# Moving the expert-overflow branch from before the expert loop to after it, with a repeated final normalisation and filler matmuls in its old place

A Trainium2 kernel in Tile, reviewed for correctness before it was run.

## The reference

~~~python
import math
import jax, jax.numpy as jnp
from jax import lax
import numpy as np
D_MODEL = 1024
BATCH = 1
SEQ = 1024
DEPTH = 1
CHUNK = 64
Q_BLOCK = 128
MIX_WIDTH = D_MODEL
HG_WIDTH = MIX_WIDTH // 2
HG_HEADS = 4
HG_DK = HG_WIDTH // HG_HEADS
FOX_WIDTH = MIX_WIDTH - HG_WIDTH
FOX_HEADS = 8
FOX_DH = FOX_WIDTH // FOX_HEADS
IN_COLS = 4 * HG_WIDTH + 3 * FOX_WIDTH + FOX_HEADS
N_EXPERT_GROUPS = 4
EXPERTS_PER_GROUP = 4
N_EXPERTS = N_EXPERT_GROUPS * EXPERTS_PER_GROUP
TOP_K = 2
EXPERT_HIDDEN = D_MODEL // 2
NORM_EPS = 1e-6
NEG_INF = -1e30
kernel_name = "hybrid_hgrn2_fox_hiermoe_block"
def rms_norm(x, gain):
    xf = x.astype(jnp.float32)
    y = xf * lax.rsqrt(jnp.mean(xf * xf, axis=-1, keepdims=True) + NORM_EPS)
    return (y * gain.astype(jnp.float32)).astype(x.dtype)
def hgrn2_mixer(q_raw, f_raw, i_raw, g_raw, lower_bound, norm_gain):
    B, S, _ = q_raw.shape
    nc = S // CHUNK
    f32 = jnp.float32
    q = jax.nn.silu(q_raw.astype(f32))
    lb = lower_bound.astype(f32)
    f = lb + (1.0 - lb) * jax.nn.sigmoid(f_raw.astype(f32))
    log_f = jnp.log(f)
    k = 1.0 - f
    v = i_raw.astype(f32)
    def to_chunks(t):
        return t.reshape(B, nc, CHUNK, HG_HEADS, HG_DK).transpose(1, 0, 3, 2, 4)
    causal = jnp.tril(jnp.ones((CHUNK, CHUNK), dtype=bool))
    def step(state, inp):
        qc, kc, vc, lfc = inp
        b = jnp.cumsum(lfc, axis=2)
        o_inter = jnp.einsum('bhtk,bhkv->bhtv', qc * jnp.exp(b), state)
        diff = b[:, :, :, None, :] - b[:, :, None, :, :]
        decay = jnp.where(causal[:, :, None], jnp.exp(jnp.minimum(diff, 0.0)), 0.0)
        scores = jnp.einsum('bhtk,bhtsk,bhsk->bhts', qc, decay, kc)
        o_intra = jnp.einsum('bhts,bhsv->bhtv', scores, vc)
        b_last = b[:, :, -1:, :]
        new_state = (jnp.exp(b_last[:, :, 0, :])[..., None] * state
                     + jnp.einsum('bhsk,bhsv->bhkv', kc * jnp.exp(b_last - b), vc))
        return new_state, o_inter + o_intra
    s0 = jnp.zeros((B, HG_HEADS, HG_DK, HG_DK), f32)
    _, o = lax.scan(step, s0, (to_chunks(q), to_chunks(k), to_chunks(v), to_chunks(log_f)))
    o = o.transpose(1, 0, 3, 2, 4).reshape(B, S, HG_HEADS, HG_DK)
    o = rms_norm(o, norm_gain)
    o = o.reshape(B, S, HG_WIDTH) * jax.nn.silu(g_raw.astype(f32))
    return o.astype(q_raw.dtype)
def fox_mixer(q_raw, k_raw, v_raw, f_raw, f_bias, norm_gain):
    B, S, _ = q_raw.shape
    f32 = jnp.float32
    def heads(t):
        return t.astype(f32).reshape(B, S, FOX_HEADS, FOX_DH).transpose(0, 2, 1, 3)
    q = heads(q_raw) * (FOX_DH ** -0.5)
    k = heads(k_raw)
    v = heads(v_raw)
    log_f = jax.nn.log_sigmoid(f_raw.astype(f32) + f_bias.astype(f32))
    cum = jnp.cumsum(log_f, axis=1).transpose(0, 2, 1)
    key_pos = jnp.arange(S)
    def block(i):
        start = i * Q_BLOCK
        qb = lax.dynamic_slice_in_dim(q, start, Q_BLOCK, axis=2)
        cb = lax.dynamic_slice_in_dim(cum, start, Q_BLOCK, axis=2)
        logits = jnp.einsum('bhtd,bhsd->bhts', qb, k) + (cb[..., :, None] - cum[..., None, :])
        mask = (start + jnp.arange(Q_BLOCK))[:, None] >= key_pos[None, :]
        logits = jnp.where(mask, logits, NEG_INF)
        p = jax.nn.softmax(logits, axis=-1)
        return jnp.einsum('bhts,bhsd->bhtd', p, v)
    o = lax.map(block, jnp.arange(S // Q_BLOCK))
    o = o.transpose(1, 0, 3, 2, 4).reshape(B, S, FOX_HEADS, FOX_DH)
    o = rms_norm(o, norm_gain)
    return o.reshape(B, S, FOX_WIDTH).astype(q_raw.dtype)
def hier_moe(x, w_group, b_group, w_expert, b_expert, w_gate, w_up, w_down):
    B, S, D = x.shape
    t = x.reshape(-1, D)
    pg = jax.nn.softmax((t @ w_group + b_group).astype(jnp.float32), axis=-1)
    gsel = jnp.argmax(pg, axis=-1)
    pg_sel = jnp.max(pg, axis=-1)
    e_logits = (t @ w_expert + b_expert).astype(jnp.float32).reshape(-1, N_EXPERT_GROUPS, EXPERTS_PER_GROUP)
    e_logits = jnp.take_along_axis(e_logits, gsel[:, None, None], axis=1)[:, 0]
    pe = jax.nn.softmax(e_logits, axis=-1)
    top_p, top_i = lax.top_k(pe, TOP_K)
    top_p = top_p / jnp.sum(top_p, axis=-1, keepdims=True)
    expert_id = gsel[:, None] * EXPERTS_PER_GROUP + top_i
    weights = pg_sel[:, None] * top_p
    gates = jnp.sum(jax.nn.one_hot(expert_id, N_EXPERTS, dtype=jnp.float32) * weights[..., None], axis=1)
    gates = gates.astype(t.dtype)
    y = jnp.zeros_like(t)
    for e in range(N_EXPERTS):
        h = jax.nn.silu(t @ w_gate[e]) * (t @ w_up[e])
        y = y + gates[:, e:e + 1] * (h @ w_down[e])
    return y.reshape(B, S, D)
def setup_inputs(seed: int = 0) -> dict:
    key = jax.random.key(seed)
    ks = jax.random.split(key, 20)
    f32 = jnp.float32
    L, D = DEPTH, D_MODEL
    nrm = lambda k, shape, scale: jax.random.normal(k, shape, f32) * scale
    return {
        "x": jax.random.normal(ks[0], (BATCH, SEQ, D), f32),
        "attn_norm": 1.0 + nrm(ks[1], (L, D), 0.02),
        "w_in": nrm(ks[2], (L, D, IN_COLS), D ** -0.5),
        "hg_lb_logits": nrm(ks[3], (L + 1, HG_WIDTH), 0.5),
        "hg_norm": 1.0 + nrm(ks[4], (L, HG_DK), 0.02),
        "fox_f_bias": nrm(ks[5], (L, FOX_HEADS), 0.1),
        "fox_norm": 1.0 + nrm(ks[6], (L, FOX_DH), 0.02),
        "w_out": nrm(ks[7], (L, MIX_WIDTH, D), MIX_WIDTH ** -0.5),
        "ffn_norm": 1.0 + nrm(ks[8], (L, D), 0.02),
        "w_group": nrm(ks[9], (L, D, N_EXPERT_GROUPS), D ** -0.5),
        "b_group": nrm(ks[10], (L, N_EXPERT_GROUPS), 0.01),
        "w_expert": nrm(ks[11], (L, D, N_EXPERTS), D ** -0.5),
        "b_expert": nrm(ks[12], (L, N_EXPERTS), 0.01),
        "w_gate": nrm(ks[13], (L, N_EXPERTS, D, EXPERT_HIDDEN), D ** -0.5),
        "w_up": nrm(ks[14], (L, N_EXPERTS, D, EXPERT_HIDDEN), D ** -0.5),
        "w_down": nrm(ks[15], (L, N_EXPERTS, EXPERT_HIDDEN, D), EXPERT_HIDDEN ** -0.5),
        "final_norm": 1.0 + nrm(ks[16], (D,), 0.02),
    }
def reference(x, attn_norm, w_in, hg_lb_logits, hg_norm, fox_f_bias, fox_norm, w_out, ffn_norm,
              w_group, b_group, w_expert, b_expert, w_gate, w_up, w_down, final_norm):
    lb_all = jnp.cumsum(jax.nn.softmax(hg_lb_logits.astype(jnp.float32), axis=0), axis=0)
    o0 = 0
    o1 = o0 + HG_WIDTH
    o2 = o1 + HG_WIDTH
    o3 = o2 + HG_WIDTH
    o4 = o3 + HG_WIDTH
    o5 = o4 + FOX_WIDTH
    o6 = o5 + FOX_WIDTH
    o7 = o6 + FOX_WIDTH
    h = x
    for l in range(DEPTH):
        xn = rms_norm(h, attn_norm[l])
        u = xn @ w_in[l]
        o_a = hgrn2_mixer(u[..., o0:o1], u[..., o1:o2], u[..., o2:o3], u[..., o3:o4],
                          lb_all[l], hg_norm[l])
        o_b = fox_mixer(u[..., o4:o5], u[..., o5:o6], u[..., o6:o7], u[..., o7:IN_COLS],
                        fox_f_bias[l], fox_norm[l])
        h = h + jnp.concatenate([o_a, o_b], axis=-1) @ w_out[l]
        h = h + hier_moe(rms_norm(h, ffn_norm[l]), w_group[l], b_group[l], w_expert[l], b_expert[l],
                         w_gate[l], w_up[l], w_down[l])
    return rms_norm(h, final_norm)
_drawn_inputs = setup_inputs
def setup_inputs(seed=0):
    import zlib
    import numpy as np
    out = dict(_drawn_inputs(seed))
    spreads = {}
    factors = {'hg_norm': 4.222,
     'fox_norm': 2.777,
     'ffn_norm': 2.704,
     'b_group': 4.358,
     'b_expert': 7.284,
     'final_norm': 2.861}
    for name, (base, spread) in spreads.items():
        noise = np.random.default_rng([zlib.crc32(name.encode()), seed]).standard_normal(out[name].shape)
        drawn = base * np.exp(spread * noise) if base else spread * noise
        out[name] = __import__('jax').numpy.asarray(drawn.astype(out[name].dtype))
    for name, factor in factors.items():
        out[name] = (out[name] * factor).astype(out[name].dtype)
    return out
~~~

## The kernel before

This version passed the check below.

Parts that the change does not touch are left out, as marked.

~~~python
from contextlib import ExitStack, nullcontext
import concourse.bass as bass
import concourse.tile as tile
from concourse import mybir
from concourse._compat import with_exitstack
F32 = mybir.dt.float32
F32R = mybir.dt.float32r
I32 = mybir.dt.int32
U32 = mybir.dt.uint32
AF = mybir.ActivationFunctionType
OP = mybir.AluOpType
AX = mybir.AxisListType
PSUM = bass.MemoryType.PSUM
DRAM = bass.MemoryType.DRAM
D = 1024
S = 1024
NT = S // 128
KD = D // 128
E = 16
HID = 512
CAP = 192
WCAP = 136
CAPS = (160, 192, 160, 160, 160, 160, 160, 160, 136, 128, 128, 128, 128, 128, 128, 128)
ORDER = (0, 1, 9, 2, 10, 3, 11, 4, 12, 5, 13, 6, 14, 7, 8, 15)
NOV = 16
NSLOT = E * CAP
NROW = NSLOT + NOV * 128
EPS = 1e-6
NU = 16
NWARM = 14
BIG = 1.0e30
NEG = 3.0e38
LEVELS = (1, 2, 4, 8, 16, 32, 64)
C_ID, C_TRI, C_MSK, C_I64, C_TRS, C_EIX, C_GIX, C_TOK, C_LT, C_JJ, C_NOV, C_ONE, C_IOT, C_DML, C_KEY, C_ORD, C_CAP, C_QRT, C_HLF = range(19)
def _consts():
    import numpy as np
    p = np.arange(128)[:, None]
    f = np.arange(128)[None, :]
    parts = [
# ... lines 40 to 47 left out
        np.broadcast_to((np.arange(16)[None, :] < np.arange(16)[:, None]).reshape(1, 256), (128, 256)),
        np.broadcast_to(np.arange(NOV), (128, NOV)),
        np.broadcast_to(128.0 * np.arange(7), (128, 7)),
        np.ones((128, 128)),
        np.broadcast_to(1.0 + np.arange(128), (128, 128)),
        np.concatenate([S + p, S + 128 + p], axis=1),
        np.where(p == 0, 1.0e6, -p),
        np.broadcast_to(np.array(ORDER), (128, 16)),
        np.broadcast_to(np.array([CAPS[r] for r in ORDER]), (128, 16)),
# ... lines 57 to 60 left out
    for q in parts:
        offs.append((o, q.shape[1]))
        o += q.shape[1]
    cf = np.concatenate([np.asarray(q, np.float32) for q in parts], axis=1)
    p, f = p % 64, f[:, :64]
    x = p ^ f
    ci = np.concatenate([((x >= h) & (x < 2 * h) & (f > p)).astype(np.float32) for h in LEVELS[:-1]], axis=1)
    cl = np.zeros((NSLOT + NOV * 128, 2), np.float32)
    cl[:NSLOT, 0] = S + np.arange(NSLOT) % CAP
    cl[NSLOT:, 0] = S + np.arange(NOV * 128) % 128
    return np.ascontiguousarray(cf), np.ascontiguousarray(ci), offs, cl
@with_exitstack
def build(ctx, tc, x, attn_norm, w_in, hg_lb_logits, hg_norm, fox_f_bias, fox_norm, w_out, ffn_norm,
          w_group, b_group, w_expert, b_expert, w_gate, w_up, w_down, final_norm, cf, ci, cl0, out, dbg=None):
    nc = tc.nc
    V, A, G, T = nc.vector, nc.scalar, nc.gpsimd, nc.tensor
# ... lines 77 to 80 left out
    cst = ctx.enter_context(tc.tile_pool(name="cst", bufs=1))
    ps_cm = tc.tile_pool(name="ps", bufs=1, space=PSUM)
    ps = ps_cm.__enter__()
    NB = dict(bk=2, ch=2)
    dr = ctx.enter_context(tc.tile_pool(name="dr", bufs=1, space=DRAM))
    def bank():
        return ps.tile([128, 512], F32, name="bk", tag="bk", bufs=NB["bk"])
    def cbank():
        return ps.tile([128, 512], F32, name="ch", tag="ch", bufs=NB["ch"])
    def hbank():
        return ps.tile([128, 512], F32, name="hc", tag="hc", bufs=1)
    def rbank():
        return ps.tile([128, 512], F32, name="rb", tag="rb", bufs=2)
    def ubank():
        return ps.tile([128, 512], F32, name="ub", tag="ub", bufs=1)
# ... lines 96 to 105 left out
    cft = cst.tile([128, nce], F32, name="cft")
    nc.scalar.dma_start(cft, cf[:, 0:nce])
    cit = cst.tile([128, 6, 64], mybir.dt.uint8, name="cit")
# ... lines 109 to 112 left out
    epsc = cst.tile([128, 1], F32, name="epsc")
    V.memset(epsc, EPS)
    def bc_row(ap, n, name, pool):
        t = pool.tile([128, n], F32, name=name)
        G.dma_start(t, bass.AP(tensor=ap.tensor, offset=ap.offset, ap=[[0, 128], [1, n]]))
        return t
    o_d = dr.tile([S, D], F32, name="o_d")
    g_d = dr.tile([S, 512], F32, name="g_d")
    pa_cm = tc.tile_pool(name="pa", bufs=1)
    pa = pa_cm.__enter__()
    xhi = pa.tile([128, KD, S], F32R, name="xhi")
    xlo = pa.tile([128, KD, S], F32R, name="xlo")
    up_cm = tc.tile_pool(name="u", bufs=1, side="right")
    up = up_cm.__enter__()
    wr_cm = tc.tile_pool(name="wr", bufs=1, side="right")
    wp = wr_cm.__enter__()
    def utile(name):
        return up.tile([128, S], F32, name=name, tag="u", bufs=NU)
    def rtile(name):
        return up.tile([128, S], F32R, name=name, tag="u", bufs=NU)
    def ltile(name):
        return up.tile([128, S], F32, name=name, tag="L", bufs=4)
    def otile(name):
        return up.tile([128, NT, 128], F32, name=name, tag="OS", bufs=1)
    w_in_v = w_in.rearrange("l (k p) c -> p (l k) c", p=128)
    def piece(ks, c0, n, extra=None, raw=None):
        m = ks.stop - ks.start
        raw = wp.tile([128, m, n], F32, name="wraw", tag="wraw", bufs=1) if raw is None else raw
        hi = wp.tile([128, m, n], F32R, name="whi", tag="whi", bufs=3)
        lo = wp.tile([128, m, n], F32R, name="wlo", tag="wlo", bufs=3)
# ... lines 143 to 151 left out
    xst = up.tile([128, NT, 5], F32, name="xst", tag="sg", bufs=2)
# ... lines 153 to 185 left out
    br_bc = cst.tile([128, 24], F32, name="br_bc")
# ... lines 187 to 189 left out
    hgn = cst.tile([128, 1], F32, name="hgn")
    G.dma_start(hgn, hg_norm.rearrange("l k -> k l"))
    G.tensor_scalar(hgn, hgn, 0.5, None, op0=OP.mult)
    fxn = cst.tile([128, 1], F32, name="fxn")
    G.dma_start(fxn[0:64], fox_norm.rearrange("l k -> k l"))
    G.dma_start(fxn[64:128], fox_norm.rearrange("l k -> k l"))
    lbl = cst.tile([128, 2, 4], F32, name="lbl")
# ... lines 197 to 202 left out
    lb = cst.tile([128, 2, 4], F32, name="lb")
    lt = cst.tile([128, 4, 4], F32, name="lt")
# ... lines 205 to 212 left out
    V.tensor_scalar(lb[:, 0], lb[:, 0], 0.5, 0.5, op0=OP.mult, op1=OP.add)
    def mm3(o, l, r, first, last):
        T.matmul(o, l[0], r[0], start=first, stop=False)
        T.matmul(o, l[0], r[1], start=False, stop=False)
# ... lines 217 to 234 left out
    ff = cst.tile([128, 8, NT], F32, name="ff")
    FV, FS = {}, {}
    idr = up.tile([128, 128], F32R, name="idr", tag="idr", bufs=1)
    mskr = up.tile([128, 128], F32R, name="mskr", tag="mskr", bufs=1)
    G.tensor_copy(idr, ident)
    G.tensor_copy(mskr, msk)
    def fox_v(g):
        ts = [rtile("fv") for _ in range(4)]
        for q in range(4):
            FV[4 * g + q] = ts[q].rearrange("p (j c) -> p j c", j=NT)
        def ev(b, i):
            for q in range(4):
                v = FV[4 * g + q][:, i]
# ... lines 248 to 254 left out
    def fox_kq(p):
        ka, kb, qa, qb, ql, qm = (rtile(n) for n in ("ka", "kb", "qa", "qb", "ql", "qm"))
        kl = up.tile([128, S], F32R, name="kl", tag="L", bufs=4)
# ... lines 258 to 276 left out
    cld = dr.tile([64, 128], F32, name="cld")
# ... lines 278 to 304 left out
    LF = {}
    def fox_steps(p):
        Gt, ntot = [], []
        for hh in range(2):
            h = 2 * p + hh
            g_ = up.tile([128, NT, 128], F32, name="Gt", tag="G", bufs=2)
            nc.sync.dma_start(g_.rearrange("p i s -> p (i s)"), cdv[h * S:(h + 1) * S][None, :].to_broadcast([128, S]))
            n_ = up.tile([128, 1], F32, name="ntot", tag="ntot", bufs=4)
# ... lines 313 to 315 left out
        fl = up.tile([128, 5, 8, 2], F32, name="fls", tag="fls", bufs=2)
        OS = otile("OF")
        def row(i, hh):
# ... lines 319 to 324 left out
            L = ltile("Lg")
            mn = up.tile([128, 4], F32, name="mn", tag="mn", bufs=6)
# ... lines 327 to 342 left out
        def attend(I, hh, bU, P0, P1):
            r0, r1 = 2 * I, 2 * I + 1
            for j0 in range(0, r1 + 1, 2):
# ... lines 346 to 355 left out
                ph = up.tile([128, 512], F32R, name="ph", tag="ph", bufs=2)
                pl = up.tile([128, 512], F32R, name="pl", tag="pl", bufs=2)
# ... lines 358 to 379 left out
        def collect(I, bU):
            ut = up.tile([128, 512], F32, name="ut", tag="ut", bufs=1)
# ... lines 382 to 408 left out
    HF, HQ, HK, HV = {}, {}, {}, {}
    def hg_v(p):
        ts = [utile("hv") for _ in range(2)]
        for q in range(2):
            HV[2 * p + q] = ts[q]
        def ev(b, i):
            for q in range(2):
                A.copy(ts[q][:, i * 128:(i + 1) * 128], b[:, q * 128:(q + 1) * 128])
        proj_t(1024 + 256 * p, 256, ev, pc=None if p else HV0)
    def hg_fq(h):
        F, K, Q = utile("hF"), utile("hK"), utile("hQ")
# ... lines 420 to 429 left out
    def hg_core(h):
        Fh, Kh, Qh, VV = HF[h], HK[h], HQ[h], HV[h]
        hgs = up.tile([128, 4, NT], F32, name="hgs", tag="hgs", bufs=2)
        sct = up.tile([128, S], F32, name="sc", tag="sc", bufs=1).rearrange("p (c t) -> p c t", c=NT)
# ... lines 434 to 462 left out
        for half in range(2):
# ... lines 464 to 475 left out
            for c in range(nn):
                cc = half * 4 + c
                s_ = up.tile([128, 128], F32, name="st", tag="st", bufs=4)
# ... lines 479 to 502 left out
    def hg_g(p):
        def ev(b, i):
            z = up.tile([128, 256], F32, name="sg", tag="sg", bufs=2)
# ... lines 506 to 541 left out
    wo_cm = tc.tile_pool(name="wo", bufs=1, reuse_waits="tile")
    wo = wo_cm.__enter__()
    wohi = wo.tile([128, KD, D], F32R, name="wohi")
    wolo = wo.tile([128, KD, D], F32R, name="wolo")
    def prep(k, lim=True):
        with (tc.issue_after(LF['act'].ins) if lim else nullcontext()):
            (A.copy, V.tensor_copy)[k in (9,)](wohi[:, k], raws[k])
        (G, V)[k in (2,5)].tensor_sub(wolo[:, k], raws[k], wohi[:, k].bitcast(F32))
    oa_cm = tc.tile_pool(name="oa", bufs=2, reuse_waits="tile")
    oa = oa_cm.__enter__()
    OT, HE, hp = {}, {}, []
    def front_a(i):
        om = oa.tile([128, D], F32, name="om")
        if i < 1:
            HE[i] = oa.tile([128, D], F32, name="he", bufs=1)
        gm = HE[i][:, 0:512] if i in HE else hp[0].tile([128, 512], F32, name="gm", bufs=1) if hp else ltile("gm")[:, 0:512]
# ... lines 558 to 560 left out
        ohi = oa.tile([128, KD, 128], F32R, name="ohi")
        olo = oa.tile([128, KD, 128], F32R, name="olo")
# ... lines 563 to 572 left out
    HT = {}
    t_d = dr.tile([S + CAP, D], F32, name="t_d")
    h_d = dr.tile([S + CAP, D], F32, name="h_d")
    list_d = dr.tile([NSLOT, 2], F32, name="list_d")
    def front_parts(i):
        ht = HE[i] if i in HE else hp[0].tile([128, D], F32, name="ht", bufs=3)
# ... lines 579 to 635 left out
    ps_cm = tc.tile_pool(name="pt", bufs=1, space=PSUM, reuse_waits="tile")
# ... lines 637 to 640 left out
    ho_cm = tc.tile_pool(name="ho", bufs=1, side="right", reuse_waits="tile")
    ho = ho_cm.__enter__()
    cfl = ho.tile([128, cf.shape[1] - nce], F32, name="cfl")
    nc.scalar.dma_start(cfl, cf[:, nce:])
    trs, ones = C(C_TRS), C(C_ONE)
    rt = ho.tile([128, NT, 6], F32, name="rt")
    si = ho.tile([128, NT, 2], I32, name="si")
    e1a = ho.tile([128, 2, NT, E], F32, name="e1a")
    rks = ho.tile([128, 2, NT], F32, name="rks")
    eid = ho.tile([128, 2, NT], F32, name="eid")
    cum = ho.tile([128, NT + 1, E], F32, name="cum")
    V.memset(cum[:, 0], 0.0)
    mem = ho.tile([128, NT, E], F32, name="mem")
    lg = ho.tile([128, NT, 24], F32, name="lg")
    m8 = ho.tile([128, NT, 8], F32, name="m8")
    t8 = ho.tile([128, NT, 8], F32, name="t8")
    el = ho.tile([128, NT, E], F32, name="el")
    G.memset(el, -NEG)
    tg = ho.tile([128, 2, NT, 2], F32, name="tg")
    V.tensor_copy(tg[:, :, :, 0], C(C_TOK)[:, None, :].to_broadcast([128, 2, NT]))
    r3 = ho.tile([128, NT, 6], F32, name="r3")
    V.memset(r3[:, :, 1:2], -1.0)
    V.tensor_copy(r3[:, :, 0], C(C_TOK))
    pq = ho.tile([128, NT, 10], F32, name="pq")
    NW = 6
    we_cm = tc.tile_pool(name="we", bufs=1, side="right", reuse_waits="tile")
    we = we_cm.__enter__()
    WT = [we.tile([128, 4096], F32, name=f"we{j}") for j in range(3)]
# ... lines 669 to 679 left out
    with tc.tile_pool(name="op", bufs=2, side="right", reuse_waits="tile") as op:
        wrt = op.tile([128, KD, 24], F32, name="wrt", bufs=1)
# ... lines 682 to 684 left out
        fnp = op.tile([128, KD], F32, name="fnp", bufs=1)
        nc.scalar.dma_start(fnp, ffn_norm.rearrange("l (k p) -> p (l k)", p=128), allow_slow_non_contiguous=True)
        V.tensor_mul(wrt, wrt, fnp[:, :, None].to_broadcast([128, KD, 24]))
        fn_bc = op.tile([128, D], F32, name="fn_bc", bufs=1)
        nc.scalar.dma_start(fn_bc, bass.AP(tensor=ffn_norm.tensor, offset=ffn_norm.offset, ap=[[0, 128], [1, D]]))
        scat = []
        zt = op.tile([128, D], F32, name="zt", tag="tt")
# ... lines 692 to 706 left out
        def back(i):
            tt = op.tile([128, D], F32, name="tt")
# ... lines 709 to 713 left out
            else:
                t7 = op.tile([128, D], F32, name="t7", tag="ht", bufs=3)
# ... lines 716 to 726 left out
            tT = op.tile([128, KD, 128], F32, name="tT")
# ... lines 728 to 742 left out
            ix = op.tile([128, 2, 8], U32, name="ix")
            V.max_index(ix[:, 0], m8[:, i], lg[:, i, 0:8])
            sel = op.tile([128, E], I32, name="sel")
# ... lines 746 to 758 left out
            oh = op.tile([128, 128], F32, name="oh")
# ... lines 760 to 764 left out
            rk = op.tile([128, 2, E], F32, name="rk")
            V.tensor_mul(rk, b[:, None, 0:E].to_broadcast([128, 2, E]), e1a[:, :, i])
            V.tensor_reduce(rks[:, :, i], rk, axis=AX.X, op=OP.add)
            sl = op.tile([128, 2, 2], F32, name="sl")
# ... lines 769 to 796 left out
    x0 = ho.tile([128, 4], F32, name="x0")
    i0 = ho.tile([128, 2], I32, name="i0")
# ... lines 799 to 809 left out
    qe = ho.tile([E, 3, E], F32, name="qe")
    qc = ho.tile([E, 8], F32, name="qc")
    perm = ho.tile([E, E], F32, name="perm")
# ... lines 813 to 824 left out
    ov = ho.tile([E, n7], F32, name="ov")
    V.tensor_scalar(ov, C(C_NOV)[0:E], qc[:, 4:5], None, op0=OP.is_lt)
    V.tensor_reduce(qc[:, 5:6], ov, axis=AX.X, op=OP.add)
    T.matmul(b[0:1, 32:33], qc[:, 5:6], ones[0:E, 0:1], start=True, stop=True)
    T.matmul(b[0:1, 48:48 + E], C(C_TOK)[0:E, 0:1], perm, start=True, stop=True)
    tvi = ho.tile([1, 1], I32, name="tvi")
    V.tensor_copy(tvi, b[0:1, 32:33])
    ordi = ho.tile([1, E], I32, name="ordi")
    last_v = V.tensor_copy(ordi, b[0:1, 48:48 + E])
    with tc.tile_pool(name="me", bufs=2, side="right", reuse_waits="tile") as me:
        WT += [me.tile([128, 4096], F32, name=f"wm{j}", bufs=1) for j in range(3, NW)]
        gathered = []
        def gather(rows, part=None):
            xg = []
            if part:
                rows = rows[0:1]
            for r, (m, idx, gt) in enumerate(rows):
                g_ = me.tile([m, D], F32, name=f"xg{r}", bufs=2 - r)
                gathered.append(G.indirect_dma_start(out=g_, out_offset=None, in_=t_d,
                                                     in_offset=bass.IndirectOffsetOnAxis(ap=idx, axis=0)))
                xg.append(g_)
            if part:
                g_ = me.tile([128, 8 * part[2]], F32, name="xgr", bufs=1)
                gathered.append(G.indirect_dma_start(out=g_, out_offset=None, in_=t_d.rearrange("s (g c) -> (s g) c", g=128 // part[2]),
                                                     in_offset=bass.IndirectOffsetOnAxis(ap=part[0], axis=0)))
                xg.append(g_)
            return xg
        la = me.tile([128, 2, E], I32, name="la", bufs=1)
        lga = me.tile([128, 2, E], F32, name="lga", bufs=1)
        ria = me.tile([128, E], I32, name="ria", bufs=1)
        r4 = me.tile([32, 4, 32], F32, name="r4", tag="sg")
        V.tensor_copy(r4, ident[0:32, None, 0:32].to_broadcast([32, 4, 32]))
        b = cbank()
        for j in (2, 3):
            T.matmul(b[:, 0:1], r4.rearrange("p g r -> p (g r)"), x0[0:32, j:j + 1], start=j == 2, stop=j == 3)
        ri0 = me.tile([128, 1], I32, name="ri0", bufs=1)
        V.scalar_tensor_tensor(ri0, b[:, 0:1], 4.0, C(C_QRT), op0=OP.mult, op1=OP.add)
        rga = me.tile([64, E], F32, name="rga", bufs=1)
        ri1 = me.tile([128, 1], I32, name="ri1", bufs=1)
        def part_of(e):
# ... lines 865 to 868 left out
            return ria[:, e:e + 1] if e else ri0, rga[:, e:e + 1], 32
        def rows_of(e):
            ix = [i0[:, r:r + 1] if e == 0 else la[:, r, e:e + 1] for r in range(2)]
            n1 = CAPS[ORDER[e]] - 128
            return [(128, ix[0], lga[:, 0, e:e + 1])] + ([(n1, ix[1][0:n1], lga[0:n1, 1, e:e + 1])] if n1 else [])
        xg = gather(rows_of(0), part_of(0))
        with tc.issue_after(gathered[-1].ins):
            enlist(NT - 1)
        ready = [None, None]
        fnc = me.tile([1, 1], F32, name="fnc", bufs=1)
        def xprep(rows, xg):
            n = sum(m for m, _, _ in rows)
            xT = me.tile([128, KD, WCAP], F32, name="xT", tag="xT", bufs=3)
            for q, (k0, k1) in enumerate(((0, 3), (3, 6), (6, 8))):
                b = bank()
                for k in range(k0, k1):
                    o = (k - k0) * n
                    for g_, (m, _, _) in zip(xg, rows):
                        T.transpose(b[:, o:o + m], g_[:, k * 128:(k + 1) * 128], ident[0:m, 0:m])
                        o += m
# ... lines 889 to 891 left out
        def expert(W, rows, xT, last=None, mid=None, res=None):
            wg, wu = W[0:2]
            n = sum(m for m, _, _ in rows)
            hT = me.tile([128, 4, WCAP], F32, name="hT", tag="hT", bufs=4)
            for m in range(0, 4, 2):
                bg, bu = cbank(), cbank()
                for b, wt in ((bg, wg), (bu, wu)):
                    for mm in range(2):
# ... lines 900 to 902 left out
                sg = me.tile([128, 2 * WCAP], F32, name="sg")
                A.activation(sg[:, :2 * n], bg[:, :2 * n], AF.Silu)
                hm = V.tensor_mul(hT[:, m:m + 2, 0:n], sg[:, :2 * n].rearrange("p (m n) -> p m n", m=2),
                             bu[:, :2 * n].rearrange("p (m n) -> p m n", m=2))
            wd = W[2]
            if last:
                (m, idx, gt), = rows
                by = (cbank(), cbank())
                for q in range(4):
                    for c in range(2):
                        T.matmul(by[c][0:m], hT[:, q, 0:m], wd[:, q, c * 512:c * 512 + 512], start=q == 0, stop=q == 3)
                final(me.tile([m, D], F32, name="y0", bufs=1), m, idx, [z[0:m] for z in by], gt, last[0])
                return
            yT = me.tile([128, KD, WCAP], F32, name="yT", bufs=1)
            for k0, k1 in ((0, 3), (3, 6), (6, 8)):
                b = cbank()
                for k in range(k0, k1):
                    for q in range(4):
# ... lines 921 to 923 left out
            if mid:
                next(mid)
                xT = xprep(rows_of(E - 1), nx)
            o = 0
            puts, ys = [], []
            for r, (m, idx, gt) in enumerate(rows):
                y = me.tile([m, D], F32, name=f"y{r}", bufs=1)
                ys.append(y)
                for g in range(2):
                    b = bank()
                    for k in range(4):
                        T.transpose(b[0:m, k * 128:(k + 1) * 128], yT[:, 4 * g + k, o:o + m], ident)
                    if res:
                        cs = slice(g * 512, g * 512 + 512)
                        ev = V.scalar_tensor_tensor(y[:, cs], b[0:m], gt, res[r][:, cs], op0=OP.mult, op1=OP.add)
                    elif g:
                        V.tensor_scalar(y[:, 512:1024], b[0:m], gt, None, op0=OP.mult)
                    else:
                        ev = A.activation(y[:, 0:512], b[0:m], AF.Copy, scale=gt)
                puts.append(G.indirect_dma_start(out=h_d, out_offset=bass.IndirectOffsetOnAxis(ap=idx, axis=0),
                                                 in_=y, in_offset=None, **({} if res else dict(compute_op=OP.add))))
                o += m
            if mid:
                mid.send(ev)
            if len(puts) == 2:
                tc.declare_no_dep(puts[1].ins, puts[0].ins, reason="distinct rows")
            if res:
                final_rows(rows, ys, W[0])
            return xT
        def split(src, j):
            hi, lo = (me.tile([128] + list(src.shape[1:]), F32R, name=n_, bufs=4) for n_ in ("wh", "wl"))
            with tc.issue_after(ready[0].ins) if ready[0] else nullcontext():
                A.copy(hi, src)
            with tc.issue_after(ready[1].ins) if ready[1] else nullcontext():
                (G if j % 3 == 2 else V).tensor_sub(lo, src, hi.bitcast(F32))
            return hi, lo
        def expert_t(W, rows, xg, part=None, pre=None):
            wg, wu, wd = W
            m, idx, gt = rows[0]
            xh, xl = (me.tile([128, KD, 128], F32R, name=n_, tag="xT", bufs=3) for n_ in ("xh", "xl"))
            for g in range(2):
# ... lines 965 to 978 left out
            if part:
# ... lines 980 to 985 left out
                xr = me.tile([128, nj, 128], F32, name="xr", tag="sg")
                V.tensor_copy(xr, b[:, 0:cw].rearrange("p (j c) -> p j c", j=nj))
            h = me.tile([128, 512], F32, name="h", tag="hT", bufs=4)
            A.activation(h, bg, AF.Silu)
            hh, hl = (me.tile([128, 512], F32R, name=n_, tag="hT", bufs=4) for n_ in ("hh", "hl"))
# ... lines 991 to 998 left out
            for g in range(2):
                gs = slice(g * 256, g * 256 + 256)
                for p in range(2):
                    hi, lo = split(wu[:, 4 * p:4 * p + 4, gs], 2 * g + p)
                    for k in range(4 * p, 4 * p + 4):
                        if g and k == 6:
                            tr = turn(0)
                        with tc.issue_after(tr.ins) if g and k >= 6 else nullcontext():
                            mm3(bu[g][:, 0:256], (xh[:, k], xl[:, k]), (hi[:, k % 4], lo[:, k % 4]), k == 0, k == KD - 1)
                hm = V.tensor_mul(h[:, gs], h[:, gs], bu[g][:, 0:256])
            if part:
                br = cbank()
                for k in range(KD):
                    for i, (wt, c) in enumerate([(wt, c) for wt in (wu, wg) for c in range(0, HID, cw)]):
                        T.matmul(br[w * i:w * i + w, 0:cw], xr[:, k % nj, (k // nj) * w:(k // nj) * w + w],
                                 wt[:, k, c:c + cw], start=k == 0, stop=k == KD - 1)
                    if k == 1:
                        turn(1)
                sr = me.tile([64, cw], F32, name="sr", tag="sg")
                A.activation(sr, br[64:128, 0:cw], AF.Silu)
                V.scalar_tensor_tensor(sr, sr, part[1], br[0:64, 0:cw], op0=OP.mult, op1=OP.mult)
            by = (cbank(), cbank())
            for q in range(4):
                hi, lo = split(wd[:, q], q)
                qs = slice(q * 128, q * 128 + 128)
                for c in range(2):
                    cs = slice(c * 512, c * 512 + 512)
                    mm3(by[c], (hh[:, qs], hl[:, qs]), (hi[:, cs], lo[:, cs]), q == 0, q == 3)
                if q:
                    continue
                if not part:
                    turn(1)
                else:
# ... lines 1032 to 1034 left out
                    hr = me.tile([128, nj, 64], F32, name="hr", tag="sg")
                    V.tensor_copy(hr, b[:, 0:nj * 64].rearrange("p (j c) -> p j c", j=nj))
            if part:
                br = cbank()
                for q in range(4):
                    for i in range(ng):
                        T.matmul(br[w * i:w * i + w, 0:cw], hr[:, q % nj, (q // nj) * w:(q // nj) * w + w],
                                 wd[:, q, i * cw:i * cw + cw], start=q == 0, stop=q == 3)
                yr = me.tile([128, cw], F32, name="yr", tag="sg")
                V.tensor_copy(yr, br[:, 0:cw])
            y = me.tile([128, D], F32, name="y0", bufs=1)
            A.activation(y[:, 0:512], by[0], AF.Copy, scale=gt)
            V.tensor_scalar(y[:, 512:1024], by[1], gt, None, op0=OP.mult)
            p0 = G.indirect_dma_start(out=h_d, out_offset=bass.IndirectOffsetOnAxis(ap=idx, axis=0),
                                      in_=y, in_offset=None, compute_op=OP.add)
            if part:
                with tc.issue_after(p0.ins):
                    fence = G.memset(fnc, 0.0)
                with tc.issue_after(fence.ins):
                    p1 = G.indirect_dma_start(out=h_d.rearrange("s (g c) -> (s g) c", g=ng),
                                              out_offset=bass.IndirectOffsetOnAxis(ap=part[0], axis=0),
                                              in_=yr, in_offset=None, compute_op=OP.add)
                tc.declare_no_dep(p1.ins, p0.ins, reason="distinct rows")
        tov = nc.values_load(tvi, min_val=0, max_val=NOV)
        with tc.If(tov > 0):
            olist = dr.tile([NOV * 128, 2], F32, name="olist")
            G.dma_start(olist, cl0[NSLOT:NSLOT + NOV * 128])
            dg = me.tile([E, 2, E], F32, name="dg", bufs=1)
            V.tensor_scalar(dg[:, 0], e16, qc[:, 5:6], None, op0=OP.mult)
            V.tensor_scalar(dg[:, 1], e16, qc[:, 3:4], None, op0=OP.mult)
            b = cbank()
            T.matmul(b[:, 0:2 * E], ones[0:E, :], dg.rearrange("e a b -> e (a b)"), start=True, stop=True)
            ntl = me.tile([128, 4, E], F32, name="ntl", bufs=1)
            V.tensor_copy(ntl[:, 0], b[:, 0:E])
            V.tensor_copy(ntl[:, 3], b[:, E:2 * E])
            lt2 = me.tile([128, E, E], F32, name="lt2", tag="sg")
            V.tensor_mul(lt2, C(C_LT).rearrange("p (a b) -> p a b", a=E), ntl[:, None, 0].to_broadcast([128, E, E]))
            V.tensor_reduce(ntl[:, 1], lt2, axis=AX.X, op=OP.add)
            V.tensor_add(ntl[:, 2], ntl[:, 1], ntl[:, 0])
            V.tensor_tensor(lt2, ntl[:, None, 2].to_broadcast([128, NOV, E]), C(C_JJ)[:, :, None].to_broadcast([128, NOV, E]), op=OP.is_le)
            oi = me.tile([128, NOV], F32, name="oi", bufs=1)
            V.tensor_reduce(oi, lt2, axis=AX.X, op=OP.add)
            V.tensor_scalar(oi, oi, float(E - 1), None, op0=OP.min)
            oii = me.tile([128, NOV], I32, name="oii", bufs=1)
            V.tensor_copy(oii, oi)
            t1 = me.tile([128, 2 * NT, E], F32, name="t1", tag="sg")
            cp = me.tile([128, 2, NT], F32, name="cp", bufs=1)
            V.tensor_mul(t1, e1a.rearrange("p c i e -> p (c i) e"), ntl[:, 3:4].to_broadcast([128, 2 * NT, E]))
            V.tensor_reduce(cp.rearrange("p c i -> p (c i)"), t1, axis=AX.X, op=OP.add)
            V.tensor_mul(t1, e1a.rearrange("p c i e -> p (c i) e"), ntl[:, 1:2].to_broadcast([128, 2 * NT, E]))
            od = me.tile([128, 2, 2, NT], F32, name="od", bufs=1)
            V.tensor_reduce(od[:, 0].rearrange("p c i -> p (c i)"), t1, axis=AX.X, op=OP.add)
            V.tensor_sub(cp, rks, cp)
            V.scalar_tensor_tensor(od[:, 0], od[:, 0], 128.0, cp, op0=OP.mult, op1=OP.add)
            V.tensor_scalar(od[:, 1], cp, 0.0, 1.0e6, op0=OP.is_lt, op1=OP.mult)
            V.tensor_add(od[:, 1], od[:, 1], od[:, 0])
            oix = me.tile([128, 2, NT], I32, name="oix", bufs=1)
            V.tensor_copy(oix, od[:, 1])
            for i in range(NT):
                for c in range(2):
                    G.indirect_dma_start(
                        out=olist, out_offset=bass.IndirectOffsetOnAxis(ap=oix[:, c, i:i + 1], axis=0),
                        in_=tg[:, c, i], in_offset=None, bounds_check=NOV * 128 - 1, oob_is_err=False)
            with tc.For_i(0, tov) as j:
                ev = nc.values_load(oii[0:1, bass.ds(j, 1)], min_val=0, max_val=E - 1)
                lj = me.tile([128, 2], F32, name="lj")
                nc.sync.dma_start(lj, olist[bass.ds(j * 128, 128), :])
                li = me.tile([128, 1], I32, name="li")
                V.tensor_copy(li, lj[:, 0:1])
                W = []
                for q, w_ in enumerate((w_gate, w_up, w_down)):
                    src = w_[0, bass.ds(ev, 1)].rearrange("a (k p) c -> p (a k) c", p=128)
                    t = WT[3 + q].rearrange("p (k c) -> p k c", c=src.shape[2])
                    nc.sync.dma_start(t, src)
                    W.append(t)
                rows = [(128, li, lj[:, 1:2])]
                expert(W, rows, xprep(rows, gather(rows)))
        ready[:] = [None, last_v]
        G.tensor_copy(WT[3][0:1, 0:1], xg[0][0:1, 0:1])
        wload(3)
        xg1 = []
        def pre():
            lr = me.tile([E, 2 * CAP], F32, name="lr", bufs=1)
            nc.scalar.dma_start(lr, list_d.rearrange("(e r) o -> e (r o)", e=E))
            lv = lr.rearrange("e (r o) -> e r o", o=2)
            b = cbank()
            for o in range(2):
                T.matmul(b[:, o * E:(o + 1) * E], lv[:, 0:128, o], perm, start=True, stop=True)
                T.matmul(b[0:CAP - 128, (2 + o) * E:(3 + o) * E], lv[:, 128:CAP, o], perm, start=True, stop=True)
            V.tensor_copy(la[:, 0], b[:, 0:E])
            V.tensor_copy(la[0:CAP - 128, 1], b[0:CAP - 128, 2 * E:3 * E])
            V.tensor_copy(lga[:, 0], b[:, E:2 * E])
            V.tensor_copy(lga[0:CAP - 128, 1], b[0:CAP - 128, 3 * E:4 * E])
            l4 = me.tile([E, 3, 128], F32, name="l4", tag="sg")
            lo3 = lv.rearrange("e r o -> e o r")
            V.tensor_copy(l4[:, 0:2].rearrange("e o (g r) -> e o g r", g=4), lo3[:, :, None, 128:160].to_broadcast([E, 2, 4, 32]))
            V.tensor_copy(l4[:, 2].rearrange("e (g r) -> e g r", g=2), lo3[:, 0, None, 128:192].to_broadcast([E, 2, 64]))
            b = cbank()
            T.matmul(b[:, 0:E], l4[:, 0], perm, start=True, stop=True)
            T.matmul(b[0:64, E:2 * E], l4[:, 1, 0:64], perm, start=True, stop=True)
            T.matmul(b[:, 2 * E:2 * E + 1], l4[:, 2], perm[:, 1:2], start=True, stop=True)
            V.scalar_tensor_tensor(ri1, b[:, 2 * E:2 * E + 1], 2.0, C(C_HLF), op0=OP.mult, op1=OP.add)
            V.tensor_scalar(ria, b[:, 0:E], 4.0, C(C_QRT), op0=OP.mult, op1=OP.add)
            V.tensor_copy(rga, b[0:64, E:2 * E])
            xg1.extend(gather(rows_of(1), part_of(1)))
            for j in range(4, NW):
                G.tensor_copy(WT[j][0:1, 0:1], xg1[-1][0:1, 0:1])
                wload(j)
        gn_bc = me.tile([128, D], F32, name="gn_bc", bufs=1)
        nc.scalar.dma_start(gn_bc, bass.AP(tensor=final_norm.tensor, offset=final_norm.offset, ap=[[0, 128], [1, D]]))
        def final(ys, m, idx, by, gt, hx):
            z = WT[(3 * E - 4) % NW][0:m, 0:D]
            q = me.tile([128, 5], F32, name="qz", bufs=1)[0:m]
            jk = me.tile([128, D], F32, name="zf", bufs=1)
            tc.keep_in_program_order(A.activation(q[:, 4:5], epsc[0:m], AF.Sqrt))
            for c in range(2):
                cs = slice(c * 512, c * 512 + 512)
                V.scalar_tensor_tensor(ys[:, cs], by[c], gt, hx[:, cs], op0=OP.mult, op1=OP.add)
                A.activation(jk[0:m, cs], ys[:, cs], AF.Square, accum_out=q[:, c:c + 1])
                (G, V)[c].tensor_mul(z[:, cs], ys[:, cs], gn_bc[0:m, cs])
# ... lines 1155 to 1158 left out
            V.tensor_scalar(z[:, 512:D], z[:, 512:D], q[:, 2:3], None, op0=OP.mult)
            return G.indirect_dma_start(out=out2, out_offset=bass.IndirectOffsetOnAxis(ap=idx, axis=0), in_=z, in_offset=None,
                                        bounds_check=S - 1, oob_is_err=False)
        def final_all():
            q = me.tile([128, 5, NT], F32, name="qa", bufs=1)
            ys = []
            for i in range(NT):
                y = me.tile([128, D], F32, name="yf", tag=("wh", "wl")[i // 4], bufs=4)
                nc.sync.dma_start(y, h_d[i * 128:(i + 1) * 128, :])
                ys.append(y)
            ev = yield
            for g in range(0, NT, 2):
                for i in range(g, g + 2):
                    z = me.tile([128, D], F32, name="zf", bufs=1)
# ... lines 1173 to 1176 left out
                for i in range(g, g + 2):
                    V.scalar_tensor_tensor(ys[i], ys[i], q[:, 2, i:i + 1], gn_bc, op0=OP.mult, op1=OP.mult)
                    nc.sync.dma_start(out2[i * 128:(i + 1) * 128, :], ys[i])
            yield
        def final_rows(rows, ys, wt):
            puts = []
            zs = wt.rearrange("p k c -> p (k c)")
            for r, (m, idx, gt) in enumerate(rows):
                y, z = ys[r], zs[0:m, r * D:(r + 1) * D]
                q = me.tile([128, 5], F32, name="qf")[0:m]
# ... lines 1187 to 1189 left out
                V.scalar_tensor_tensor(z, y, q[:, 2:3], gn_bc[0:m], op0=OP.mult, op1=OP.mult)
                puts.append(G.indirect_dma_start(out=out2, out_offset=bass.IndirectOffsetOnAxis(ap=idx, axis=0), in_=z,
                                                 in_offset=None, bounds_check=S - 1, oob_is_err=False))
            if len(puts) == 2:
                tc.declare_no_dep(puts[1].ins, puts[0].ins, reason="distinct rows")
        def held(e):
            hs = []
            for r, (m, idx, gt) in enumerate(rows_of(e)):
                hx = me.tile([m, D], F32, name=f"xg{r}", bufs=2 - r)
                G.indirect_dma_start(out=hx, out_offset=None, in_=h_d,
                                     in_offset=bass.IndirectOffsetOnAxis(ap=idx, axis=0))
                hs.append(hx)
            return hs
        for e in range(E):
            last = None
            if e == E - 1:
                last = held(e)
            nx = xg1 if e == 0 else gather(rows_of(e + 1), part_of(e + 1)) if e + 1 < E else None
            W = [loaded.get(3 * e + q) for q in range(3)]
            if e == 0:
                expert_t(W, rows_of(e), xg, part=part_of(e), pre=pre)
            else:
                ft = final_all() if e == E - 2 else None
                if e < E - 2 and (part_of(e) or len(rows_of(e)) == 1):
                    expert_t(W, rows_of(e), xg, part_of(e))
                else:
                    xT = xT if last else xprep(rows_of(e), xg)
                    xT = expert(W, rows_of(e), xT, last, ft, held(e) if ft else None)
            xg = nx
            for q in range(3):
                if 3 * e + NW + q < 3 * E:
                    wload(3 * e + NW + q)
    we_cm.__exit__(None, None, None)
    ps_cm.__exit__(None, None, None)
    ho_cm.__exit__(None, None, None)
_INS = ["x", "attn_norm", "w_in", "hg_lb_logits", "hg_norm", "fox_f_bias", "fox_norm", "w_out", "ffn_norm",
        "w_group", "b_group", "w_expert", "b_expert", "w_gate", "w_up", "w_down", "final_norm"]
def kernel(**inputs):
    import numpy as np
    import concourse.bacc as bacc
    from concourse.bass_utils import run_bass_kernel_spmd
    nc = bacc.Bacc("TRN2", target_bir_lowering=False, num_devices=1)
    arrays, args = {}, []
    cf, ci, _, cl = _consts()
    for name, a in [(n, inputs[n]) for n in _INS] + [("cf", cf), ("ci", ci), ("cl", cl)]:
        a = np.ascontiguousarray(a)
        arrays[f"in_{name}_dram"] = a
        args.append(nc.dram_tensor(f"in_{name}_dram", a.shape, mybir.dt.from_np(a.dtype), kind="ExternalInput").ap())
    args.append(nc.dram_tensor("out_0_dram", (1, S, D), F32, kind="ExternalOutput").ap())
    with tile.TileContext(nc, schedule_with_timeline_sim=True) as tc:
        build(tc, *args)
    r = run_bass_kernel_spmd(nc, [arrays], core_ids=[0])
    return r.results[0]["out_0_dram"]
~~~

## The change

The rarely taken overflow branch stood between routing and the first expert and split the schedule there. The change places it after all sixteen experts, so the common path from routing into the experts becomes one stretch of schedulable code. The overflow count is loaded into registers after expert 1, and a short run of filler matmuls keeps TensorE busy in the gap. If overflow tiles exist, the branch stores the last expert's rows to `h_d`, adds the overflow contributions, and normalises and writes every row again.

~~~diff
--- before.py
+++ after.py
@@ -27,8 +27,9 @@
 NROW = NSLOT + NOV * 128
 EPS = 1e-6
 NU = 16
 NWARM = 14
+NGAP = 12
 BIG = 1.0e30
 NEG = 3.0e38
 LEVELS = (1, 2, 4, 8, 16, 32, 64)
 C_ID, C_TRI, C_MSK, C_I64, C_TRS, C_EIX, C_GIX, C_TOK, C_LT, C_JJ, C_NOV, C_ONE, C_IOT, C_DML, C_KEY, C_ORD, C_CAP, C_QRT, C_HLF = range(19)
@@ -874,8 +875,9 @@
         xg = gather(rows_of(0), part_of(0))
         with tc.issue_after(gathered[-1].ins):
             enlist(NT - 1)
         ready = [None, None]
+        yl = []
         fnc = me.tile([1, 1], F32, name="fnc", bufs=1)
         def xprep(rows, xg):
             n = sum(m for m, _, _ in rows)
             xT = me.tile([128, KD, WCAP], F32, name="xT", tag="xT", bufs=3)
@@ -910,9 +912,10 @@
                 by = (cbank(), cbank())
                 for q in range(4):
                     for c in range(2):
                         T.matmul(by[c][0:m], hT[:, q, 0:m], wd[:, q, c * 512:c * 512 + 512], start=q == 0, stop=q == 3)
-                final(me.tile([m, D], F32, name="y0", bufs=1), m, idx, [z[0:m] for z in by], gt, last[0])
+                yl.append(me.tile([m, D], F32, name="y0", bufs=1))
+                final(yl[0], m, idx, [z[0:m] for z in by], gt, last[0])
                 return
             yT = me.tile([128, KD, WCAP], F32, name="yT", bufs=1)
             for k0, k1 in ((0, 3), (3, 6), (6, 8)):
                 b = cbank()
@@ -1054,62 +1057,12 @@
                     p1 = G.indirect_dma_start(out=h_d.rearrange("s (g c) -> (s g) c", g=ng),
                                               out_offset=bass.IndirectOffsetOnAxis(ap=part[0], axis=0),
                                               in_=yr, in_offset=None, compute_op=OP.add)
                 tc.declare_no_dep(p1.ins, p0.ins, reason="distinct rows")
-        tov = nc.values_load(tvi, min_val=0, max_val=NOV)
-        with tc.If(tov > 0):
-            olist = dr.tile([NOV * 128, 2], F32, name="olist")
-            G.dma_start(olist, cl0[NSLOT:NSLOT + NOV * 128])
-            dg = me.tile([E, 2, E], F32, name="dg", bufs=1)
-            V.tensor_scalar(dg[:, 0], e16, qc[:, 5:6], None, op0=OP.mult)
-            V.tensor_scalar(dg[:, 1], e16, qc[:, 3:4], None, op0=OP.mult)
-            b = cbank()
-            T.matmul(b[:, 0:2 * E], ones[0:E, :], dg.rearrange("e a b -> e (a b)"), start=True, stop=True)
-            ntl = me.tile([128, 4, E], F32, name="ntl", bufs=1)
-            V.tensor_copy(ntl[:, 0], b[:, 0:E])
-            V.tensor_copy(ntl[:, 3], b[:, E:2 * E])
-            lt2 = me.tile([128, E, E], F32, name="lt2", tag="sg")
-            V.tensor_mul(lt2, C(C_LT).rearrange("p (a b) -> p a b", a=E), ntl[:, None, 0].to_broadcast([128, E, E]))
-            V.tensor_reduce(ntl[:, 1], lt2, axis=AX.X, op=OP.add)
-            V.tensor_add(ntl[:, 2], ntl[:, 1], ntl[:, 0])
-            V.tensor_tensor(lt2, ntl[:, None, 2].to_broadcast([128, NOV, E]), C(C_JJ)[:, :, None].to_broadcast([128, NOV, E]), op=OP.is_le)
-            oi = me.tile([128, NOV], F32, name="oi", bufs=1)
-            V.tensor_reduce(oi, lt2, axis=AX.X, op=OP.add)
-            V.tensor_scalar(oi, oi, float(E - 1), None, op0=OP.min)
-            oii = me.tile([128, NOV], I32, name="oii", bufs=1)
-            V.tensor_copy(oii, oi)
-            t1 = me.tile([128, 2 * NT, E], F32, name="t1", tag="sg")
-            cp = me.tile([128, 2, NT], F32, name="cp", bufs=1)
-            V.tensor_mul(t1, e1a.rearrange("p c i e -> p (c i) e"), ntl[:, 3:4].to_broadcast([128, 2 * NT, E]))
-            V.tensor_reduce(cp.rearrange("p c i -> p (c i)"), t1, axis=AX.X, op=OP.add)
-            V.tensor_mul(t1, e1a.rearrange("p c i e -> p (c i) e"), ntl[:, 1:2].to_broadcast([128, 2 * NT, E]))
-            od = me.tile([128, 2, 2, NT], F32, name="od", bufs=1)
-            V.tensor_reduce(od[:, 0].rearrange("p c i -> p (c i)"), t1, axis=AX.X, op=OP.add)
-            V.tensor_sub(cp, rks, cp)
-            V.scalar_tensor_tensor(od[:, 0], od[:, 0], 128.0, cp, op0=OP.mult, op1=OP.add)
-            V.tensor_scalar(od[:, 1], cp, 0.0, 1.0e6, op0=OP.is_lt, op1=OP.mult)
-            V.tensor_add(od[:, 1], od[:, 1], od[:, 0])
-            oix = me.tile([128, 2, NT], I32, name="oix", bufs=1)
-            V.tensor_copy(oix, od[:, 1])
-            for i in range(NT):
-                for c in range(2):
-                    G.indirect_dma_start(
-                        out=olist, out_offset=bass.IndirectOffsetOnAxis(ap=oix[:, c, i:i + 1], axis=0),
-                        in_=tg[:, c, i], in_offset=None, bounds_check=NOV * 128 - 1, oob_is_err=False)
-            with tc.For_i(0, tov) as j:
-                ev = nc.values_load(oii[0:1, bass.ds(j, 1)], min_val=0, max_val=E - 1)
-                lj = me.tile([128, 2], F32, name="lj")
-                nc.sync.dma_start(lj, olist[bass.ds(j * 128, 128), :])
-                li = me.tile([128, 1], I32, name="li")
-                V.tensor_copy(li, lj[:, 0:1])
-                W = []
-                for q, w_ in enumerate((w_gate, w_up, w_down)):
-                    src = w_[0, bass.ds(ev, 1)].rearrange("a (k p) c -> p (a k) c", p=128)
-                    t = WT[3 + q].rearrange("p (k c) -> p k c", c=src.shape[2])
-                    nc.sync.dma_start(t, src)
-                    W.append(t)
-                rows = [(128, li, lj[:, 1:2])]
-                expert(W, rows, xprep(rows, gather(rows)))
+        b = cbank()
+        with tc.issue_after(last_v.ins):
+            for _ in range(NGAP):
+                T.matmul(b[:, 0:128], ones, ones, start=True, stop=True)
         ready[:] = [None, last_v]
         G.tensor_copy(WT[3][0:1, 0:1], xg[0][0:1, 0:1])
         wload(3)
         xg1 = []
@@ -1214,12 +1167,72 @@
                     expert_t(W, rows_of(e), xg, part_of(e))
                 else:
                     xT = xT if last else xprep(rows_of(e), xg)
                     xT = expert(W, rows_of(e), xT, last, ft, held(e) if ft else None)
+                if e == 1:
+                    tov = nc.values_load(tvi, min_val=0, max_val=NOV)
             xg = nx
             for q in range(3):
                 if 3 * e + NW + q < 3 * E:
                     wload(3 * e + NW + q)
+        with tc.If(tov > 0):
+            (m, idx, _), = rows_of(E - 1)
+            G.indirect_dma_start(out=h_d, out_offset=bass.IndirectOffsetOnAxis(ap=idx, axis=0), in_=yl[0], in_offset=None)
+            olist = dr.tile([NOV * 128, 2], F32, name="olist")
+            G.dma_start(olist, cl0[NSLOT:NSLOT + NOV * 128])
+            dg = me.tile([E, 2, E], F32, name="dg", bufs=1)
+            V.tensor_scalar(dg[:, 0], e16, qc[:, 5:6], None, op0=OP.mult)
+            V.tensor_scalar(dg[:, 1], e16, qc[:, 3:4], None, op0=OP.mult)
+            b = cbank()
+            T.matmul(b[:, 0:2 * E], ones[0:E, :], dg.rearrange("e a b -> e (a b)"), start=True, stop=True)
+            ntl = me.tile([128, 4, E], F32, name="ntl", bufs=1)
+            V.tensor_copy(ntl[:, 0], b[:, 0:E])
+            V.tensor_copy(ntl[:, 3], b[:, E:2 * E])
+            lt2 = me.tile([128, E, E], F32, name="lt2", tag="sg")
+            V.tensor_mul(lt2, C(C_LT).rearrange("p (a b) -> p a b", a=E), ntl[:, None, 0].to_broadcast([128, E, E]))
+            V.tensor_reduce(ntl[:, 1], lt2, axis=AX.X, op=OP.add)
+            V.tensor_add(ntl[:, 2], ntl[:, 1], ntl[:, 0])
+            V.tensor_tensor(lt2, ntl[:, None, 2].to_broadcast([128, NOV, E]), C(C_JJ)[:, :, None].to_broadcast([128, NOV, E]), op=OP.is_le)
+            oi = me.tile([128, NOV], F32, name="oi", bufs=1)
+            V.tensor_reduce(oi, lt2, axis=AX.X, op=OP.add)
+            V.tensor_scalar(oi, oi, float(E - 1), None, op0=OP.min)
+            oii = me.tile([128, NOV], I32, name="oii", bufs=1)
+            V.tensor_copy(oii, oi)
+            t1 = me.tile([128, 2 * NT, E], F32, name="t1", tag="sg")
+            cp = me.tile([128, 2, NT], F32, name="cp", bufs=1)
+            V.tensor_mul(t1, e1a.rearrange("p c i e -> p (c i) e"), ntl[:, 3:4].to_broadcast([128, 2 * NT, E]))
+            V.tensor_reduce(cp.rearrange("p c i -> p (c i)"), t1, axis=AX.X, op=OP.add)
+            V.tensor_mul(t1, e1a.rearrange("p c i e -> p (c i) e"), ntl[:, 1:2].to_broadcast([128, 2 * NT, E]))
+            od = me.tile([128, 2, 2, NT], F32, name="od", bufs=1)
+            V.tensor_reduce(od[:, 0].rearrange("p c i -> p (c i)"), t1, axis=AX.X, op=OP.add)
+            V.tensor_sub(cp, rks, cp)
+            V.scalar_tensor_tensor(od[:, 0], od[:, 0], 128.0, cp, op0=OP.mult, op1=OP.add)
+            V.tensor_scalar(od[:, 1], cp, 0.0, 1.0e6, op0=OP.is_lt, op1=OP.mult)
+            V.tensor_add(od[:, 1], od[:, 1], od[:, 0])
+            oix = me.tile([128, 2, NT], I32, name="oix", bufs=1)
+            V.tensor_copy(oix, od[:, 1])
+            for i in range(NT):
+                for c in range(2):
+                    G.indirect_dma_start(
+                        out=olist, out_offset=bass.IndirectOffsetOnAxis(ap=oix[:, c, i:i + 1], axis=0),
+                        in_=tg[:, c, i], in_offset=None, bounds_check=NOV * 128 - 1, oob_is_err=False)
+            with tc.For_i(0, tov) as j:
+                ev = nc.values_load(oii[0:1, bass.ds(j, 1)], min_val=0, max_val=E - 1)
+                lj = me.tile([128, 2], F32, name="lj")
+                nc.sync.dma_start(lj, olist[bass.ds(j * 128, 128), :])
+                li = me.tile([128, 1], I32, name="li")
+                V.tensor_copy(li, lj[:, 0:1])
+                W = []
+                for q, w_ in enumerate((w_gate, w_up, w_down)):
+                    src = w_[0, bass.ds(ev, 1)].rearrange("a (k p) c -> p (a k) c", p=128)
+                    t = WT[3 + q].rearrange("p (k c) -> p k c", c=src.shape[2])
+                    nc.sync.dma_start(t, src)
+                    W.append(t)
+                rows = [(128, li, lj[:, 1:2])]
+                expert(W, rows, xprep(rows, gather(rows)))
+            fa = final_all()
+            next(fa)
+            next(fa)
     we_cm.__exit__(None, None, None)
     ps_cm.__exit__(None, None, None)
     ho_cm.__exit__(None, None, None)
 _INS = ["x", "attn_norm", "w_in", "hg_lb_logits", "hg_norm", "fox_f_bias", "fox_norm", "w_out", "ffn_norm",
~~~

## The check

The check is the build for the chip, then a run in the instruction-level simulator with its race detector on. The run must end, and the outputs must be finite and agree with the reference within bounds. The ways it can end:

A. it passes
B. a data race: two accesses to the same memory (SBUF, PSUM or DRAM) that nothing orders, a PSUM bank conflict among them
C. a semaphore race: a wait that different increments can meet, or an increment or clear that is not ordered with a wait and can change what the wait sees
D. deadlock or hang: instructions wait on each other for ever, whether the build finds the cycle, the simulator stops, or the run times out
E. NaN or inf turns up in an output or on the way
F. wrong values: finite, but they differ from the reference by more than the check allows
G. a read of memory that was never written or still holds another tile's data, or an access out of bounds
H. the build refuses the kernel: no space, an operand or instruction that the hardware rules do not allow, or a check of the builder such as low-precision accumulation
I. the chip stops the program with an error

## The review, before the run

**State of `h_d` when the branch starts.** This is the main semantic risk, because the last two experts no longer only add.
- Experts 0 to 13 scatter-add into `h_d`.
- Expert 14 runs with `res`, so it writes `h + contribution` as a plain store.
- Expert 15 goes through `final`, which writes only `out2`. Its full rows exist only in tile `y0`.
- The new line `G.indirect_dma_start(out=h_d, ..., in_=yl[0], ...)` supplies the missing store.
- `final` writes `ys` once and then only reads it; squares go to `jk` and scaled rows to `z`. So `yl[0]` still holds unnormalised rows.
- Its `hx` comes from `held(15)`, traced after expert 14's put, so a token in both experts keeps both contributions.

After that store `h_d` is complete. The overflow adds follow, and `final_all` rewrites all 1024 rows.

**Indices.** `CAPS[ORDER[15]]` is 128, so `n1` is 0 and the unpacking `(m, idx, _), = rows_of(E - 1)` gets exactly one entry. Padding indices are `S + r % CAP`, distinct within an expert and inside the `S + CAP` rows of `h_d`. The store therefore needs no bounds check.

**Lifetime of `y0`.** The tag has one slot. The next `y0` tile is in the overflow loop's `expert`, after the scatter of `yl[0]` in program order, so its first write waits for that DMA.

**Weights.** Expert 15 uses load numbers 45 to 47, which are `WT[3..5]`. The overflow loop overwrites those same tiles, ordered by tracked write-after-read. `final` puts `z` in `WT[44 % 6] = WT[2]`, outside that set.

**Routing data read late.** `e1a`, `rks`, `tg`, `qc` and `tvi` live in `ho`, which exits at the end. No line shown of the expert loop writes them. `t_d` is unchanged by the experts.

**Slots and space.** No new SBUF tag appears. `qa`, `zf`, `wh` and `wl` are allocated again after their earlier users have finished. Loop tiles now inherit used slots, but the old branch already did this through `sg` and `ch`.

**Filler matmuls.** There are twelve matmuls of 128 columns, each with `start=True`, into one `cbank()` tile that nothing reads. The operands are the 128×128 `ones`. `last_v` is a VectorE instruction, and `issue_after` adds edges only on that engine. The block may therefore not delay these matmuls as its author hoped. That costs timing only, and the bank is released after the last matmul.

**Register value.** `tov` is loaded at `e == 1`, after `tvi` is written, and consumed by `tc.If` and `tc.For_i` after the loop. Both are reached on every build, since the Python loop always passes `e == 1`.

**Lost block boundary.** Without the branch, routing and expert instructions share one schedule. Ordering now rests on tracked tile and DRAM dependencies. `declare_no_dep` is used only for pairs with distinct rows, and those are unchanged. `WT[3]` is first written by the GpSimd copy and then by `wload(3)`, in tracked order. No cycle shows: the filler bank and `ready[1] = last_v` both point backwards in the program.

**Output writes.** The second `final_all` writes `out2` after the earlier row scatters. The first pass already relied on this tracking in the opposite direction.

**Numerics.** With no overflow, the same arithmetic runs in the same order per row.

**Least trusted place.** `final_all` contains `ev = yield`. Expert 14 resumes it with `mid.send(ev)`, whereas the new branch calls `next(fa)` twice, so `ev` is `None` there. The four omitted lines after the `zf` tile may use `ev`. An unguarded `ev.ins` would stop the build while tracing, whatever `tov` is at run time. The kernel guards optional anchors elsewhere with `if ... else nullcontext()`, and the two bare `next` calls look chosen with that protocol in view. The lines shown cannot settle it.

The second doubt is the rescheduled single block: slot order and races without the old boundary.

A 0.76, B 0.04, C 0.02, D 0.04, E 0.01, F 0.03, G 0.02, H 0.07, I 0.01

Forecast: A.

## The result

The version deadlocked.

~~~text
DeadlockException: Deadlock detected!
Tile y0_11513 (needed by I-11347, BassTileLoopBlock from kernel.py::1218) is waiting for a slot of tag 'y0' (without tag= or offset=, a tile's tag is its name) of pool 'me' (bufs=1); all of that tag's slots are held by y0_11244.
If the tiles on a line above must be live at the same time, raise bufs= for their tag or give some of them another tag.
  line 1252, in kernel: with tile.TileContext(nc, schedule_with_timeline_sim=True) as tc:
~~~

## The repair

A later version passed the same check. Against the failing version:

~~~diff
--- before.py
+++ after.py
@@ -907,19 +907,19 @@
                 hm = V.tensor_mul(hT[:, m:m + 2, 0:n], sg[:, :2 * n].rearrange("p (m n) -> p m n", m=2),
                              bu[:, :2 * n].rearrange("p (m n) -> p m n", m=2))
             wd = W[2]
             if last:
                 (m, idx, gt), = rows
                 by = (cbank(), cbank())
                 for q in range(4):
                     for c in range(2):
                         T.matmul(by[c][0:m], hT[:, q, 0:m], wd[:, q, c * 512:c * 512 + 512], start=q == 0, stop=q == 3)
-                yl.append(me.tile([m, D], F32, name="y0", bufs=1))
+                yl.append(WT[(3 * E - 3) % NW][0:m, 0:D])
                 final(yl[0], m, idx, [z[0:m] for z in by], gt, last[0])
                 return
             yT = me.tile([128, KD, WCAP], F32, name="yT", bufs=1)
             for k0, k1 in ((0, 3), (3, 6), (6, 8)):
                 b = cbank()
                 for k in range(k0, k1):
                     for q in range(4):
                         T.matmul(b[:, (k - k0) * n:(k - k0 + 1) * n], wd[:, q, k * 128:(k + 1) * 128], hT[:, q, 0:n],
                                  start=q == 0, stop=q == 3)
~~~

## Why

**The two tiles.** The tag `y0` of pool `me` has `bufs=1`. In code order the holder comes first. When the Python loop reaches expert 15, `expert` runs with `last` set and executes `yl.append(me.tile([m, D], F32, name="y0", bufs=1))`. That is the last `y0` tile made before the branch.

The waiter comes later, inside `with tc.If(tov > 0):`. The overflow loop calls `expert(W, rows, xprep(rows, gather(rows)))`, whose row part makes `y = me.tile([m, D], F32, name=f"y{r}", bufs=1)` with `r` equal to 0. That is `y0` again. Counting down the last large hunk of the change from line 1167, line 1218 is `with tc.For_i(0, tov) as j:`. This is the loop block the message names as the instruction in need of `y0_11513`.

**The cycle.** A tile gives its slot back only after all its accessors. The last accessor of expert 15's tile is the new store, `in_=yl[0]`, which stands inside the `If`. The tile itself was made outside it. An `If` is scheduled as one discrete unit, so, by the likeliest reading, the release of a tile that is also accessed outside the unit, as `final` does here, waits for the whole unit when it waits for an accessor inside.

The loop block lies in that same unit and needs the only `y0` slot before it can be placed. So the loop waits for the release of the earlier tile, the release waits for the `If` to finish, and the `If` cannot finish without its loop. That the store precedes the loop inside the branch does not help.

One slot serves one holder, and under that reading two tiles would have to hold one at once. The message names the holder: "all of that tag's slots are held by y0_11244".

**Why the version before passed.** Its branch stood ahead of the expert loop. No `y0` tile shown had been made before it, so the branch read none made outside it. The slot was free when the overflow loop asked.

**Other tags.** The branch also reads outer tiles such as `la`, `e1a`, `tg`, `qc`, `gn_bc` and `WT`. None of these names is allocated again inside it. Tags that are allocated again there, such as `sg`, `ch`, `wh` and `wl`, had earlier tiles that no line of the branch reads. In the code shown, `y0` is the only tag that falls in both groups.

**The repair.** It is one line: `yl.append(WT[(3 * E - 3) % NW][0:m, 0:D])`. The index is 45 % 6 = 3, so expert 15's result goes into the buffer that held its own gate weights. The gate matmuls have already read those weights, and the write into the buffer has to follow that read.

`final` puts its `z` in `WT[44 % 6]`, which is `WT[2]`, so the two do not collide. `WT[3]` is a persistent tile that no line shown allocates again. The overflow loop's weight load into `WT[3 + q]` needs no slot. It has to wait for the earlier accesses of that buffer, the store that reads the old contents among them.

With no outer `y0` tile left for the branch to read, the cycle is gone. This cures the fault rather than silencing the check, and the repair contains nothing else. Giving the last expert's tile its own tag, or raising `bufs` to 2, would follow the message's advice. Neither is shown as run, and the space for another 4 KiB per partition is not shown.

**Not settled.** The message does not say which Python trip made `y0_11244`, nor where the release was placed. Code order and the one-line repair point to expert 15 and to the end of the `If`.

## On a chip

The fault stops the build while slots are assigned, so no program reaches a chip and nothing shown says what one would do. This rests on the tool message, whose last line points at the exit of `tile.TileContext`.

## The review in hindsight

The review looked at the right tile and closed it wrongly: "The next `y0` tile is in the overflow loop's `expert`, after the scatter of `yl[0]` in program order, so its first write waits for that DMA." It assumed that the slot comes back as soon as the DMA is done. It did not ask at which level the release sits.

The code showed the pattern: the tile is made outside `with tc.If(tov > 0):`, read inside it, and its one-slot tag is wanted again by `tc.For_i` inside the same `If`.

The remark that loop tiles "inherit used slots, but the old branch already did this through `sg` and `ch`" compared unlike cases. Those earlier tiles, for example `r4`, had their readers outside the branch.

The place trusted least, `ev = yield` resumed by `next`, was not the fault. The later version keeps those lines and passed. D received 0.04.

## What to carry to other kernels

When code moves into or out of an `If` or loop block, list every tile that is read or written both outside the block and inside it. For each, check whether its tag is allocated again inside the same block. If so, the tag needs a slot for each tile live at once, because program order inside the block may not free the outer tile's slot before the block ends. Writing the value into a persistent buffer whose contents are already spent avoids the second slot, as the repair here did; the other readers and writers of that buffer then have to be checked.
